# A change to a kernel

A Trainium2 kernel in raw Bass. Each change is traced through the code before it is run; then its result is given, and at the end why.

## The inputs

From the reference program:

~~~python
D_MODEL = 1024
BATCH = 1
SEQ = 512
DEPTH = 2
GRID_W = 64
CTX_LEN = 256
HEAD_DIM = 64
ROPE_BASE = 10000.0
NORM_EPS = 1e-6
BLOCK = 128
A_HEADS = 8
A_KV_HEADS = 2
A_GROUP = A_HEADS // A_KV_HEADS
A_WINDOW = 128
A_WIDTH = A_HEADS * HEAD_DIM
A_KV_WIDTH = A_KV_HEADS * HEAD_DIM
B_INNER = D_MODEL
B_HEAD_DIM = 64
B_HEADS = B_INNER // B_HEAD_DIM
B_GROUPS = 2
B_HPG = B_HEADS // B_GROUPS
B_STATE = 128
B_CONV = 5
B_CHUNK = 128
B_XBC = B_INNER + 2 * B_GROUPS * B_STATE
C_HEADS = D_MODEL // (2 * HEAD_DIM)
C_VDIM = 2 * HEAD_DIM
C_WIDTH = C_HEADS * C_VDIM
EVEN_SPLITS = (A_WIDTH, A_KV_WIDTH, A_KV_WIDTH, A_WIDTH, B_INNER, B_XBC, 2 * B_HEADS)
EVEN_IN = A_WIDTH + A_KV_WIDTH + A_KV_WIDTH + A_WIDTH + B_INNER + B_XBC + 2 * B_HEADS
EVEN_MIX = A_WIDTH + B_INNER
ODD_IN = 4 * C_WIDTH
N_EVEN = (DEPTH + 1) // 2
N_ODD = DEPTH // 2
kernel_name = 'hybrid_swa_ssd_diffattn_prefix_trunk'
~~~

The reference program's inputs, by name, type and shape:

~~~text
x: float32 [1, 512, 1024]
c: float32 [1, 1024]
ctx: float32 [1, 256, 1024]
c_ctx: float32 [1024]
mod_w: float32 [2, 1024, 3072]
mod_b: float32 [2, 3072]
norm_w: float32 [2, 1024]
ev_w_in: float32 [1, 1024, 3872]
ev_w_out: float32 [1, 1536, 1024]
ev_q_norm: float32 [1, 64]
ev_k_norm: float32 [1, 64]
ev_sink: float32 [1, 8]
ev_conv_w: float32 [1, 5, 1536]
ev_conv_b: float32 [1, 1536]
ev_dt_bias: float32 [1, 2, 16]
ev_a_log: float32 [1, 2, 16]
ev_d_skip: float32 [1, 16]
ev_ssm_norm: float32 [1, 1024]
od_w_in: float32 [1, 1024, 4096]
od_w_out: float32 [1, 1024, 1024]
od_q_norm: float32 [1, 64]
od_k_norm: float32 [1, 64]
od_lambda: float32 [1, 4, 64]
od_head_norm: float32 [1, 128]
~~~

## The kernel

This version passes the check below. Parts that the changes do not touch are left out, as marked.

~~~python
from contextlib import ExitStack
import math
import numpy as np
import concourse.bass as bass
from concourse import mybir
P = 128
D = 1024
KD = D // P
SEQ, CTX = 512, 256
NX, NC = SEQ // P, CTX // P
NT = NX + NC
TOK = SEQ + CTX
HD = 64
SLAB = 512
RING = 3
EPS = 1e-6
GRID_W = 64
ROPE_BASE = 10000.0
A_HEADS, A_KV = 8, 2
A_GROUP = A_HEADS // A_KV
A_W = A_HEADS * HD
A_KVW = A_KV * HD
B_HEADS, B_G, B_N = 16, 2, 128
B_INNER = D
TAPS = 5
XBC = B_INNER + 2 * B_G * B_N
FT = XBC // P
COL_Q, COL_K = 0, A_W
COL_V = COL_K + A_KVW
COL_GA = COL_V + A_KVW
COL_Z = COL_GA + A_W
COL_XBC = COL_Z + B_INNER
COL_DT = COL_XBC + XBC
KVDT = 2 * A_KVW + 2 * B_HEADS
EVEN_MIX = A_W + B_INNER
KM = EVEN_MIX // P
C_HEADS, C_V = 8, 128
LAMBDA_INIT = 0.8 - 0.6 * math.exp(-0.3)
SCALE = HD ** -0.5
NEG = -1e30
F32 = mybir.dt.float32
BF16 = mybir.dt.bfloat16
ALU = mybir.AluOpType
ACT = mybir.ActivationFunctionType
AXX = mybir.AxisListType.X
ROW_C, ROW_CC, ROW_NORM, ROW_MODB = 0, 8, 16, 32
ROWS1 = 64
ROW_TAP, ROW_CONVB, ROW_SSM, ROW_HEAD = 0, TAPS * FT, TAPS * FT + FT, TAPS * FT + FT + KD
ROWS2 = ROW_HEAD + 1
SEGS = (("x", 0, SEQ, NX), ("c", SEQ, CTX, NC))
def stages_layer0():
    st = [("params", 0), ("params", 1)]
    st += [("mod", 0, s) for s in range(4)]
    st += [("modcol", 0)]
    st += [("norm", 0, t) for t in range(NT)]
    st += [("trn", 0, k, s) for k in range(KD) for s in range(2)]
    conv_order = [8, 9, 10, 11, 0, 1, 2, 3, 4, 5, 6, 7]
    for n, f in enumerate(conv_order):
        st.append(("xbc", f, 0))
        if n >= 1:
            st.append(("silu", conv_order[n - 1]))
        st.append(("xbc", f, 1))
        if n >= 1 and conv_order[n - 1] not in (10, 11):
            st.append(("xtr", conv_order[n - 1]))
    st += [("kvdt", 0), ("silu", conv_order[-1]), ("kvdt", 1), ("xtr", conv_order[-1])]
    st += [("kvdt", t) for t in range(2, NT)]
    st += [("dt", 0), ("dt", 1)]
    fill = []
    fill += [("ga", f, s) for f in range(4) for s in range(2)]
    fill += [("mod", 0, 4), ("mod", 0, 5)] + [("mod", 1, s) for s in range(6)]
    steps = [(1, 5), (1, 4), (1, 3), (1, 2), (1, 1), (1, 0), (0, 4), (0, 5), (0, 0), (0, 1), (0, 2), (0, 3)]
    quads = [(d, c, q) for d, c in steps for q in (1, 0, 3, 2)]
    for n in range(len(quads) + 2):
        if n < len(quads):
            d, c, q = quads[n]
            if n % 4 == 0:
                st.append(("cb", d, c))
            st.append(("seg", d, c, q))
        if n >= 2:
            d, c, q = quads[n - 2]
            st.append(("intra", d, c, q))
            if q % 2 == 0:
                st.append(("ysum", d, c, q // 2))
        if n < len(quads) and n % 4 in (1, 2):
            st.append((("inter", "state")[n % 4 - 1],) + quads[n][:2])
        if n % 3 == 1 and fill:
            st.append(fill.pop(0))
    st += fill + [("xres",), ("gates", 0)]
    for t in range(NT):
        st += [("q", t)]
        if t >= 1:
            st += [("qtr", t - 1)]
    st.append(("qtr", NT - 1))
    att = [(t, g) for t in range(NT) for g in range(A_KV)]
    heads = [(t, g, i) for t, g in att for i in range(A_GROUP)]
    fill = [("z", t, n) for n in range(2) for t in range(NT)]
    for n in range(len(heads) + 1):
        if n < len(heads):
            st.append(("score",) + heads[n])
        if n >= 1:
            st.append(("ptr",) + heads[n - 1])
            if heads[n - 1][2] == A_GROUP - 1:
                st.append(("pv",) + heads[n - 1][:2])
        if n % 4 == 1 and fill:
            st.append(fill.pop(0))
    st += fill
    st += [("ynorm", t) for t in range(NT)]
    st += [("ytr", k, s) for k in range(KD) for s in range(2)]
    st += [("out0", n, t) for n in range(2) for t in range(NT)]
    return st
def stages_layer1():
    st = [("modcol", 1)]
    st += [("norm", 1, t) for t in range(NT)]
    st += [("trn", 1, k, s) for k in range(KD) for s in range(2)]
    st += [("k1", n, t) for n in range(2) for t in range(NT)]
    st += [("v1", n, t) for n in range(2) for t in range(NT)]
    st += [("q1", 0, t) for t in range(NX)]
    fill = [("g1", 0, t) for t in range(NX)] + [("q1", 1, t) for t in range(NX)] + [("g1", 1, t) for t in range(NX)]
    work = [(h, t) for h in range(C_HEADS) for t in range(NX)]
    for n in range(len(work) + 2):
        if n < len(work):
            h, t = work[n]
            if t == 0:
                st += [("hq", h), ("hk", h, 0), ("hk", h, 1)]
            st += [("sc1", h, t, 0), ("sc1", h, t, 1)]
        if 1 <= n <= len(work):
            st.append(("ptr1",) + work[n - 1])
        if n >= 2:
            st.append(("pv1",) + work[n - 2])
        if fill:
            st.append(fill.pop(0))
    st += fill + [("gates", 1)]
    st += [("hnorm", t) for t in range(NX)]
    st += [("otr", h) for h in range(C_HEADS)]
    st += [("out1", n, t) for n in range(2) for t in range(NX)]
    return st
STAGES = stages_layer0() + stages_layer1()
def count_stages():
    seen, out = {}, {}
    for s in STAGES:
        seen[s[0]] = seen.get(s[0], 0) + 1
        out[s] = seen[s[0]]
    return out, seen
AT, TOTAL = count_stages()
assert len(AT) == len(STAGES)
def at(*stage):
    return AT[stage]
UNIT_STAGES = ("params", "mod", "modcol", "trn", "xbc", "kvdt", "dt", "q", "ga", "z", "pv", "ytr", "out0",
               "k1", "v1", "q1", "g1", "hq", "hk", "pv1", "otr", "out1")
UNITS = [s for s in STAGES if s[0] in UNIT_STAGES]
UNIT = {s: n for n, s in enumerate(UNITS)}
def slabs_of(stage):
    kind = stage[0]
# ... lines 154 to 157 left out
    if kind in ("kvdt", "q", "ga"):
# ... lines 159 to 163 left out
    if kind in ("k1", "v1", "q1", "g1", "out1"):
        return [(kind, stage[1])]
    return []
SLABS, LAST_USE = [], {}
# ... lines 168 to 172 left out
SLAB_NO = {k: n for n, k in enumerate(SLABS)}
SLAB_DMAS = [2 if k == ("kvdt",) else 1 for k in SLABS]
def slab_landed(n):
    return 16 * sum(SLAB_DMAS[m] for m in range(n % RING, n + 1, RING))
def ordinal(kinds):
    return {s: n for n, s in enumerate([s for s in STAGES if s[0] in kinds])}
TR = ordinal(("xtr", "qtr"))
SEGU = ordinal(("cb", "seg"))
FIRST_STEP = ((1, NT - 1), (0, NX))
LAST_STEP = ((1, 0), (0, NX - 1))
STATEU = {}
# ... lines 184 to 187 left out
STEPS = [s[1:] for s in STAGES if s[0] == "cb"]
STEP = {s: n for n, s in enumerate(STEPS)}
SEG = ordinal(("seg",))
SCORE = ordinal(("score",))
SC1 = ordinal(("sc1",))
HEADU = ordinal(("q", "k1", "q1"))
HEADN = {s: n - NT for s, n in HEADU.items()}
GATE = ordinal(("ga", "z", "g1"))
GATES = list(GATE)
PVS = [s for s in STAGES if s[0] == "pv"]
PV1S = [s for s in STAGES if s[0] == "pv1"]
SEGS_ = list(SEG)
def rope_tables():
    n_freq = HD // 4
    tok = np.arange(SEQ)
    inv = (np.float32(ROPE_BASE) ** (-np.arange(n_freq, dtype=np.float32) / n_freq)).astype(np.float32)
    row = (tok // GRID_W).astype(np.float32)[:, None] * inv
    col = (tok % GRID_W).astype(np.float32)[:, None] * inv
    ang = np.concatenate([row, row, col, col], -1).astype(np.float32)
    cos, sin = np.cos(ang), np.sin(ang)
    sign = np.where((np.arange(HD) // n_freq) % 2 == 0, -1.0, 1.0).astype(np.float32)
    both = np.stack([cos, sin * sign])
    return np.ascontiguousarray(both.reshape(2, NX, P, HD).transpose(2, 0, 1, 3).reshape(P, 2 * NX * HD)
                                ).astype(np.float32)
def triangles():
    k, j = np.arange(P)[:, None], np.arange(P)[None, :]
    parts = [k == j, k <= j, k >= j, k > j, k < j]
    parts = [np.asarray(m, np.float32) for m in parts]
    parts += [np.where(j >= k, 0.0, NEG), np.where(j <= k, 0.0, NEG)]
    return np.ascontiguousarray(np.concatenate(parts, 1)).astype(np.float32)
def build(nc, ins, out):
# ... lines 219 to 222 left out
    mod_dram = nc.dram_tensor("mod_rows_dram", (2, 2, 3 * D), F32, kind="Internal").ap()
    with ExitStack() as ctx:
        def sb(name, width, dt=F32):
            return ctx.enter_context(nc.sbuf_tensor(name, [P, width], dt))[:, :]
        def sem(name):
            return ctx.enter_context(nc.semaphore(name))
        ps = ctx.enter_context(nc.psum_tensor("ps", [P, 8, 512], F32))[:, :, :]
        ring = sb("ring", RING * KD * SLAB)
        hT = sb("hT", KD * TOK).rearrange("p (k t) -> p k t", k=KD)
        xs_all = sb("xs_all", NT * D)
        y_all = sb("y_all", NT * D)
        POOL = 19456
        pool_mem = sb("pool_mem", POOL)
        def carve(start, width):
            assert start + width <= POOL, (start, width)
            return pool_mem[:, start:start + width]
# ... lines 239 to 255 left out
        ident, le, ge, gt, lt = (consts[:, n * P:(n + 1) * P] for n in range(5))
# ... lines 257 to 294 left out
        k1v = carve(0, NT * D).rearrange("p (t n) -> p t n", t=NT)
        q1v = carve(6144, NX * D).rearrange("p (t n) -> p t n", t=NX)
        g1v = carve(10240, NX * D).rearrange("p (t n) -> p t n", t=NX)
        L1 = 14336
        qpad = carve(L1, 2 * SEQ).rearrange("p (c t) -> p c t", c=2)
        kT1 = carve(L1 + 1024, TOK)
        probT1 = carve(L1 + 1792, 768).rearrange("p (b t) -> p b t", b=NT)
        sq1 = carve(L1 + 2560, 512)
        rope_a1, rope_b1 = carve(L1 + 3072, 512), carve(L1 + 3584, 512)
        rope_t1 = carve(L1 + 4096, 1024).rearrange("p (w a t d) -> p w a t d", w=2, a=2, t=NX)
        rope_raw1 = carve(0, 512).rearrange("p (a t d) -> p a t d", a=2, t=NX)
        gate_th1 = xs_all[:, NX * D + 1536:NX * D + 2048]
        prob1 = xs_all[:, NX * D:NX * D + 1536].rearrange("p (c n) -> p c n", c=2)
        gate_bc1, gate_b1 = carve(0, D), carve(D, D)
        res_tmp1 = carve(2 * D, 2 * 512).rearrange("p (r n) -> p r n", r=2)
        xin = xs_all.rearrange("p (t n) -> p t n", t=NT)
        xs = xin
        x1 = xin
        xhat = y_all.rearrange("p (t n) -> p t n", t=NT)
        yacc = xhat
        v1v = xhat
        junk = hT.rearrange("p k t -> p (k t)")[:, 0:D]
        junk1 = carve(7680, D)
        rows1 = carve(0, P)[0:ROWS1, :]
        rows2 = carve(P, P)[0:ROWS2, :]
# ... lines 320 to 322 left out
        ss_o, rs_o = stat[:, 60:92], stat[:, 92:124]
        rmax, rsum, rinv = stat[:, 124:132], stat[:, 132:140], stat[:, 140:148]
        nmax, esink = stat[:, 148:156], stat[:, 156:164]
# ... lines 326 to 332 left out
        unit_ready = sem("unit_ready")
# ... lines 334 to 350 left out
        gate_tanh, head_sq, head_ss, head_rstd, qk_ready = (sem(n) for n in (
            "gate_tanh", "head_sq", "head_ss", "head_rstd", "qk_ready"))
# ... lines 353 to 357 left out
        o_sq, o_rstd, o_ready, o_gated = sem("o_sq"), sem("o_rstd"), sem("o_ready"), sem("o_gated")
        sc_ready, nmax1, prob1_ready, a_ready, pt1_ready, pt1_done = (sem(n) for n in (
            "sc_ready", "nmax1", "prob1_ready", "a_ready", "pt1_ready", "pt1_done"))
# ... lines 361 to 364 left out
        def chained(eng, chain):
            n = [0]
            def link(instr):
                n[0] += 1
                instr.then_inc(chain, 1)
                eng.wait_ge(chain, n[0])
            return link
        def wait_unit(eng, stage):
            eng.wait_ge(unit_ready, UNIT[stage] + 1)
        def wait_done(eng, stage):
            n = UNIT[stage]
            eng.wait_ge(unit_done[n % 2], n // 2 + 1)
        def wait_done_upto(eng, stage):
            n = UNIT[stage]
            for m in (n - 1, n):
                eng.wait_ge(unit_done[m % 2], m // 2 + 1)
        def bank_of(stage):
            return ps[:, UNIT[stage] % 2, :]
        def done_sem(stage):
            return unit_done[UNIT[stage] % 2]
        def pair(n):
            b = 2 + 2 * (n % 2)
            return ps[:, b:b + 2, :].rearrange("p b n -> p (b n)")
        pt_bank = ps[:, 6:8, :].rearrange("p b n -> p (b n)")
        def slab_ap(key):
            n = SLAB_NO[key]
            k = 6 if key[0] == "out0" else KD
            return ring[:, (n % RING) * KD * SLAB:(n % RING) * KD * SLAB + k * SLAB].rearrange(
                "p (k n) -> p k n", k=k)
# ... lines 394 to 412 left out
        def local_tiles(t):
            return [] if t >= NX else list(range(max(0, t - 1), min(NX - 1, t + 1) + 1))
# ... lines 415 to 454 left out
        def _(pe):
            def begin(stage):
                n = UNIT[stage]
                if n >= 2:
                    pe.wait_ge(unit_done[n % 2], n // 2)
                return ps[:, n % 2, :]
            def slabs(stage):
                for key in slabs_of(stage):
                    n = SLAB_NO[key]
                    pe.wait_ge(slab_in[n % RING], slab_landed(n))
                return [slab_ap(key) for key in slabs_of(stage)]
            def project(stage, width, lhs_of, rhs_of, count):
                bank = begin(stage)
                for k in range(count):
                    mm = pe.matmul(bank[:, 0:width], lhs_of(k), rhs_of(k), start=(k == 0), stop=(k == count - 1))
                mm.then_inc(unit_ready, 1)
            def token_major(stage, t, width=SLAB):
                (w,) = slabs(stage)
                project(stage, width, lambda k: hT[:, k, t * P:(t + 1) * P], lambda k: w[:, k, 0:width], KD)
            def feature_major(stage, f, s):
                (w,) = slabs(stage)
                _, first, count, _ = SEGS[s]
                project(stage, count, lambda k: w[:, k, f * P:(f + 1) * P],
                        lambda k: hT[:, k, first:first + count], KD)
            def turn(stage, blocks):
                bank = begin(stage)
                for j, b in enumerate(blocks):
                    mm = pe.transpose(bank[:, j * P:(j + 1) * P], b, ident)
                mm.then_inc(unit_ready, 1)
            for stage in STAGES:
# ... lines 485 to 506 left out
                    pe.wait_ge(xhat_ready, at("norm", layer, first // P + tiles - 1))
# ... lines 508 to 623 left out
                elif kind == "ptr":
# ... lines 625 to 630 left out
                    for j in range(nb):
                        mm = pe.transpose(pt_bank[:, j * P:(j + 1) * P], prob[:, n % 2, (6 - nb + j) * P:(7 - nb + j) * P],
                                          ident)
                    mm.then_inc(pt_ready, 1)
                elif kind == "pv":
                    t, g = a
                    pe.wait_ge(pt_done, SCORE[("score", t, g, A_GROUP - 1)] + 1)
                    tiles = local_tiles(t) + [NX, NX + 1]
                    bank = begin(stage)
                    for j, kt in enumerate(tiles):
                        mm = pe.matmul(bank, vdup[:, kt, g, :, :], probT[:, j, :, :], start=(j == 0),
                                       stop=(j == len(tiles) - 1))
                    mm.then_inc(unit_ready, 1)
                elif kind == "ytr":
                    k, s = a
                    _, first, _, tiles = SEGS[s]
                    pe.wait_ge(y_ready, at("ynorm", first // P + tiles - 1))
                    turn(stage, [yacc[:, first // P + j, k * P:(k + 1) * P] for j in range(tiles)])
                elif kind == "out0":
# ... lines 650 to 660 left out
                elif kind == "hq":
                    h = a[0]
                    pe.wait_ge(qk_ready, NT + HEADN[("q1", h // 4, NX - 1)] + 1)
                    turn(stage, [q1v[:, t, h * P:(h + 1) * P] for t in range(NX)])
                elif kind == "hk":
                    h, s = a
                    pe.wait_ge(qk_ready, NT + HEADN[("k1", 1, NT - 1)] + 1)
                    turn(stage, [k1v[:, t, h * P:(h + 1) * P] for t in (range(NX) if s == 0 else range(NX, NT))])
                elif kind == "sc1":
                    h, t, c = a
                    n = SC1[stage]
                    if n == 0:
                        pe.wait_ge(prob_ready, len(SCORE))
                    if n >= 2:
                        pe.wait_ge(prob1_ready, n - 1)
# ... lines 676 to 679 left out
                    for lo, hi in ((0, 512), (512, TOK)):
                        mm = pe.matmul(pair(n)[:, lo:hi], qpad[:, c, t * P:(t + 1) * P], kT1[:, lo:hi],
                                       start=True, stop=True)
                    mm.then_inc(sc_ready, 1)
                elif kind == "ptr1":
                    n = at(*stage) - 1
                    if n == 0:
                        pe.wait_ge(pt_done, len(SCORE))
                    else:
                        pe.wait_ge(pt1_done, n)
                    pe.wait_ge(a_ready, n + 1)
                    for j in range(NT):
                        mm = pe.transpose(pt_bank[:, j * P:(j + 1) * P], prob1[:, 0, j * P:(j + 1) * P], ident)
                    mm.then_inc(pt1_ready, 1)
                elif kind == "pv1":
                    h, t = a
                    pe.wait_ge(pt1_done, at(*stage))
                    if stage == ("pv1", 0, 0):
                        wait_done_upto(pe, ("v1", 1, NT - 1))
                    bank = begin(stage)
                    for j in range(NT):
                        mm = pe.matmul(bank[:, 0:P], probT1[:, j, :], v1v[:, j, h * P:(h + 1) * P],
                                       start=(j == 0), stop=(j == NT - 1))
                    mm.then_inc(unit_ready, 1)
                elif kind == "otr":
                    pe.wait_ge(o_ready, NX)
                    turn(stage, [g1v[:, t, a[0] * P:(a[0] + 1) * P] for t in range(NX)])
                elif kind == "out1":
                    if a == (0, 0):
                        wait_done_upto(pe, ("otr", C_HEADS - 1))
                    token_major(stage, a[1])
        @block.vector
        def _(dve):
            link = chained(dve, dve_chain)
            V = nc.vector
            def ropes(src, groups, wtab, wrow, token_tile, ta, tb):
                v = src.rearrange("p (h d) -> p h d", d=HD)
                a = ta[:, 0:groups * HD].rearrange("p (h d) -> p h d", d=HD)
# ... lines 718 to 733 left out
            def gain_tables(tab, raw, wq, wk):
                for w, row in ((0, wq), (1, wk)):
                    V.tensor_tensor(tab[:, w, 0, :, :], raw[:, 0, :, :],
                                    row.unsqueeze(1).to_broadcast([P, NX, HD]), ALU.mult)
                    m = row.rearrange("p (a b j) -> p a b j", a=2, b=2)
                    for half in range(2):
                        for b in range(2):
                            at_ = slice((2 * half + b) * 16, (2 * half + b + 1) * 16)
                            last = V.tensor_tensor(tab[:, w, 1, :, at_], raw[:, 1, :, at_],
                                                   m[:, half, 1 - b, :].unsqueeze(1).to_broadcast([P, NX, 16]),
                                                   ALU.mult)
                link(last)
            V.memset(ones, 1.0)
            V.memset(neg_half, -0.5).then_inc(pool_start, 1)
            dve.wait_ge(const_in, 32)
            V.tensor_copy(identb, ident).then_inc(edges_ready, 1)
            V.tensor_copy(edges[:, P:3 * P], edges_f32).then_inc(edges_ready, 1)
            for stage in STAGES:
                kind, a = stage[0], stage[1:]
                if kind == "params":
# ... lines 754 to 757 left out
                    if a[0] == 0:
                        dve.wait_ge(tanh_c, 1)
                        link(V.scalar_tensor_tensor(out=silu_c, in0=silu_c, scalar=1.0, in1=vec1[:, 0:16],
                                                    op0=ALU.add, op1=ALU.mult))
                        V.tensor_scalar(silu_c, silu_c, 0.5, None, ALU.mult).then_inc(silu_c_ready, 1)
                    else:
                        link(V.tensor_scalar(halftap, vec2[:, 0:ROW_SSM], 0.5, None, ALU.mult))
# ... lines 765 to 768 left out
                elif kind == "modcol":
# ... lines 770 to 772 left out
                    V.tensor_tensor(cols, bank_of(stage)[:, 0:32].rearrange("p (r n) -> p r n", r=2),
                                    vec1[:, ROW_MODB + 16 * layer:ROW_MODB + 16 * (layer + 1)].unsqueeze(1)
                                    .to_broadcast([P, 2, 16]), ALU.add).then_inc(done_sem(stage), 1)
                    wait_done(dve, stage)
                    gains = gain_cols.rearrange("p (r n) -> p r n", r=2)
                    V.scalar_tensor_tensor(
                        out=gains, in0=cols[:, :, 8:16], scalar=1.0,
                        in1=vec1[:, ROW_NORM + 8 * layer:ROW_NORM + 8 * (layer + 1)].unsqueeze(1)
                        .to_broadcast([P, 2, 8]), op0=ALU.add, op1=ALU.mult).then_inc(cols_ready, 1)
                elif kind == "norm":
                    layer, t = a
                    dve.wait_ge(rstd_ready, at(*stage))
                    V.tensor_scalar(xhat[:, t, :], xin[:, t, :], rs_x[:, layer * NT + t:layer * NT + t + 1], None,
                                    ALU.mult).then_inc(xhat_ready, 1)
# ... lines 787 to 901 left out
                elif kind == "ysum":
# ... lines 903 to 906 left out
                    if (d, c) in FIRST_STEP:
                        dve.wait_ge(xdt_ready, step + 1)
                        V.tensor_tensor(part, part, ps[:, 5 + g, :], ALU.add).then_inc(intra_done, 1)
                    else:
                        V.tensor_tensor(y_in[:, g, :], y_in[:, g, :], ps[:, 5 + g, :], ALU.add
# ... lines 912 to 923 left out
                elif kind in ("q", "k1", "q1"):
# ... lines 925 to 932 left out
                    if stage == ("k1", 0, 0):
# ... lines 934 to 940 left out
                        link(V.tensor_tensor(l4[:, :, 0, :], l4[:, :, 0, :], l4[:, :, 1, :], ALU.mult))
                        V.tensor_reduce(lam_e[:, 0:2], l4[:, :, 0, :], AXX, ALU.add).then_inc(lam_ready, 1)
                    sq = (qk_sq if kind == "q" else sq1)[:, 0:groups * HD]
                    if n >= 1:
                        dve.wait_ge(qk_ready, n)
                    dve.wait_ge(head_sq, n + 1)
                    V.tensor_reduce(ss_h[:, 0:groups], sq.rearrange("p (h d) -> p h d", d=HD), AXX, ALU.add
# ... lines 948 to 968 left out
                    V.tensor_tensor(buf.rearrange("p (h d) -> p h d", d=HD),
                                    ta[:, 0:groups * HD].rearrange("p (h d) -> p h d", d=HD),
                                    rs_h[:, first:first + groups].unsqueeze(2).to_broadcast([P, groups, HD]), ALU.mult
                                    ).then_inc(qk_ready, 1)
                elif kind in ("score", "sc1"):
                    if kind == "score":
# ... lines 975 to 978 left out
                        r = n % 8
                        link(V.tensor_reduce(rmax[:, r:r + 1], pair(n)[:, first:768], AXX, ALU.max))
                        h = 4 * g + i
                        V.tensor_scalar(nmax[:, r:r + 1], rmax[:, r:r + 1], -SCALE, nsink[:, h:h + 1],
                                        ALU.mult, ALU.min).then_inc(nmax_ready, 1)
                    else:
                        n = SC1[stage]
                        dve.wait_ge(sc_ready, n + 1)
                        r = n % 8
                        link(V.tensor_reduce(rmax[:, r:r + 1], pair(n)[:, 0:TOK], AXX, ALU.max))
                        V.tensor_scalar(nmax[:, r:r + 1], rmax[:, r:r + 1], -SCALE, None, ALU.mult
                                        ).then_inc(nmax1, 1)
                elif kind == "ptr":
                    t, g, i = a
                    n = SCORE[("score",) + a]
                    r, first = n % 8, 512 - len(local_tiles(t)) * P
                    dve.wait_ge(prob_ready, n + 1)
                    link(V.tensor_scalar(rinv[:, r:r + 1], rsum[:, r:r + 1], esink[:, r:r + 1], 2.0, ALU.add, ALU.mult))
                    link(V.reciprocal(rinv[:, r:r + 1], rinv[:, r:r + 1]))
                    V.tensor_scalar(prob[:, n % 2, first:768], prob[:, n % 2, first:768], rinv[:, r:r + 1], None,
                                    ALU.mult).then_inc(probn_ready, 1)
                elif kind == "pv":
                    t, g = a
                    wait_unit(dve, stage)
                    src = bank_of(stage).rearrange("p (j u t) -> p u j t", u=2, t=P)
# ... lines 1004 to 1008 left out
                elif kind == "z":
# ... lines 1010 to 1012 left out
                    V.scalar_tensor_tensor(out=zg, in0=gate_thz[:, n % 2, :], scalar=1.0, in1=bank_of(stage),
                                           op0=ALU.add, op1=ALU.mult).then_inc(done_sem(stage), 1)
                    wait_done(dve, stage)
                    part = yacc[:, t, n_ * SLAB:(n_ + 1) * SLAB]
# ... lines 1017 to 1036 left out
                elif kind in ("out0", "out1"):
# ... lines 1038 to 1047 left out
                        dve.wait_ge(x1_ready if kind == "out0" else out_ready, u - 1)
                    V.tensor_tensor(tmp, bank_of(stage), gate, ALU.mult).then_inc(done_sem(stage), 1)
                    wait_done(dve, stage)
                    part = x1[:, t, n * SLAB:(n + 1) * SLAB]
                    V.tensor_tensor(part, part, tmp, ALU.add).then_inc(x1_ready if kind == "out0" else out_ready, 1)
                elif kind == "g1":
                    n_, t = a
                    n = GATE[stage]
                    dve.wait_ge(gate_tanh, n + 1)
                    V.scalar_tensor_tensor(out=g1v[:, t, n_ * SLAB:(n_ + 1) * SLAB], in0=gate_th1, scalar=1.0,
                                           in1=bank_of(stage), op0=ALU.add, op1=ALU.mult
                                           ).then_inc(done_sem(stage), 1)
                elif kind == "ptr1":
                    h, t = a
                    n = at(*stage) - 1
                    if n == 0:
                        dve.wait_ge(lam_exp, 1)
                        link(V.tensor_tensor(neg_lam, lam_e[:, 3:4], lam_e[:, 2:3], ALU.subtract))
                        link(V.tensor_scalar(neg_lam, neg_lam, -LAMBDA_INIT, None, ALU.add))
                    dve.wait_ge(prob1_ready, 2 * n + 2)
                    r = (2 * n) % 8
                    link(V.reciprocal(rinv[:, r:r + 2], rsum[:, r:r + 2]))
                    link(V.tensor_tensor(rinv[:, r + 1:r + 2], rinv[:, r + 1:r + 2], neg_lam, ALU.mult))
                    link(V.tensor_scalar(prob1[:, 1, :], prob1[:, 1, :], rinv[:, r + 1:r + 2], None, ALU.mult))
                    V.scalar_tensor_tensor(out=prob1[:, 0, :], in0=prob1[:, 0, :], scalar=rinv[:, r:r + 1],
                                           in1=prob1[:, 1, :], op0=ALU.mult, op1=ALU.add).then_inc(a_ready, 1)
                elif kind == "pv1":
                    h, t = a
                    dve.wait_ge(o_sq, at(*stage))
                    if h % 4 == 0:
                        wait_done(dve, ("g1", h // 4, t))
                    part = g1v[:, t, h * P:(h + 1) * P]
                    V.tensor_tensor(part, bank_of(stage)[:, 0:P], part, ALU.mult).then_inc(done_sem(stage), 1)
                elif kind == "hnorm":
                    t = a[0]
                    dve.wait_ge(o_rstd, t + 1)
                    wait_done_upto(dve, ("pv1", C_HEADS - 1, NX - 1))
                    g3 = g1v[:, t, :].rearrange("p (h d) -> p h d", h=C_HEADS)
                    V.tensor_tensor(g3, g3, rs_o[:, t * 8:(t + 1) * 8].unsqueeze(2).to_broadcast([P, C_HEADS, P]),
                                    ALU.mult).then_inc(o_ready, 1)
                elif kind == "otr":
                    h = a[0]
                    if h % 2 == 0:
                        wait_unit(dve, stage)
                        V.tensor_scalar(hT[:, h, 0:SEQ], bank_of(stage), head_gain, None, ALU.mult
                                        ).then_inc(done_sem(stage), 1)
        @block.scalar
        def _(act):
            link = chained(act, act_chain)
            A = nc.scalar
            for stage in STAGES:
                kind, a = stage[0], stage[1:]
                if kind == "params" and a[0] == 0:
                    wait_done(act, stage)
                    A.activation(silu_c, vec1[:, 0:16], ACT.Tanh, scale=0.5).then_inc(tanh_c, 1)
                elif kind == "mod":
                    layer, s = a
# ... lines 1105 to 1112 left out
                elif kind == "modcol":
                    layer = a[0]
                    act.wait_ge(mod_stored, 16 * at("mod", layer, 3 if layer == 0 else 5))
                    act.dma_start(mod_blk, mod_dram[layer, :, 0:2 * D].rearrange("r (k p) -> r k p", p=P)
                                  ).then_inc(mod_rows, 16)
                elif kind == "norm":
# ... lines 1119 to 1121 left out
                    else:
                        act.wait_ge(x1_ready, at("out0", 1, t))
                    if at(*stage) > 1:
                        act.wait_ge(sq_ready, at(*stage) - 1)
                    A.activation(junk if layer == 0 else junk1, xin[:, t, :], ACT.Square, accum_out=ss_x[:, layer * NT + t:layer * NT + t + 1]
                                 ).then_inc(sq_ready, 1)
                elif kind == "trn":
                    layer, k, s = a
                    if s == 1:
                        act.wait_ge(cols_ready, at("modcol", layer))
                        wait_unit(act, stage)
                        A.activation(hT[:, k, SEQ:TOK], bank_of(stage)[:, 0:CTX], ACT.Identity,
# ... lines 1134 to 1157 left out
                elif kind == "dt":
                    if a[0] == 0:
                        v, e, u, w, m, n_ = (dt_tmp[:, j, :] for j in range(6))
                        act.wait_ge(dt_dve, 1)
                        A.activation(e, n_, ACT.Exp).then_inc(dt_exp, 1)
                        act.wait_ge(dt_dve, 2)
                        A.activation(m, m, ACT.Ln).then_inc(dt_exp, 1)
                        A.activation(alog, alog, ACT.Exp).then_inc(dt_exp, 1)
                        wait_unit(act, stage)
                        A.activation(decay, bank_of(stage)[:, 0:384], ACT.Exp).then_inc(done_sem(stage), 1)
                    else:
                        wait_unit(act, stage)
# ... lines 1170 to 1214 left out
                elif kind == "score":
# ... lines 1216 to 1220 left out
                    A.activation(prob[:, n % 2, first:768], pair(n)[:, first:768], ACT.Exp, bias=nmax[:, r:r + 1],
                                 scale=SCALE, accum_out=rsum[:, r:r + 1]).then_inc(prob_ready, 1)
                elif kind == "ptr":
                    t, g, i = a
# ... lines 1225 to 1232 left out
                elif kind == "ynorm":
# ... lines 1234 to 1237 left out
                    else:
                        act.wait_ge(pt_done, len(SCORE))
                        wait_unit(act, PVS[-1])
                    A.activation(prob_junk, yacc[:, t, :], ACT.Square, scale=0.5, accum_out=ss_y[:, t:t + 1]
                                 ).then_inc(y_sq, 1)
                elif kind == "ytr":
                    k, s = a
                    if s == 1:
                        wait_unit(act, stage)
                        A.activation(hT[:, k, SEQ:TOK], bank_of(stage)[:, 0:CTX], ACT.Copy,
                                     scale=vec2[:, ROW_SSM + k:ROW_SSM + k + 1]).then_inc(done_sem(stage), 1)
                elif kind == "xres":
                    act.wait_ge(xdt_ready, len(STEPS))
                    act.wait_ge(xw_ready, len(STEPS) - 2)
                    for t in range(NT):
                        src = x_in[t * P:(t + 1) * P, :] if t < NX else ctx_in[(t - NX) * P:(t - NX + 1) * P, :]
                        act.dma_start(xin[:, t, :], src).then_inc(xres_in, 16)
                elif kind == "gates":
                    layer = a[0]
                    act.wait_ge(mod_stored, 16 * at("mod", 1, 5))
                    if layer == 0:
                        act.wait_ge(st_done, len(STATEU))
                        act.wait_ge(seg_done[0], len([s for s in SEGU.values() if s % 2 == 0]))
                        act.wait_ge(seg_done[1], len([s for s in SEGU.values() if s % 2 == 1]))
                        for r in range(2):
                            act.dma_start(gate_bc[:, r, :], mod_dram[0, r, 2 * D:3 * D].partition_broadcast(P)
# ... lines 1264 to 1267 left out
                    else:
                        wait_unit(act, ("hk", C_HEADS - 1, 1))
                        act.dma_start(gate_bc1, mod_dram[1, 0, 2 * D:3 * D].partition_broadcast(P)
                                      ).then_inc(gate1_in, 16)
# ... lines 1272 to 1286 left out
                        A.copy(kT1[:, lo:hi], bank[:, 0:hi - lo]).then_inc(done_sem(stage), 1)
                elif kind == "v1":
                    if a == (0, 0):
                        act.wait_ge(lam_ready, 1)
                        A.activation(lam_e[:, 2:4], lam_e[:, 0:2], ACT.Exp).then_inc(lam_exp, 1)
                    wait_unit(act, stage)
                    A.copy(v1v[:, a[1], a[0] * SLAB:(a[0] + 1) * SLAB], bank_of(stage)).then_inc(done_sem(stage), 1)
                elif kind == "sc1":
                    h, t, c = a
                    n = SC1[stage]
                    r = n % 8
                    act.wait_ge(nmax1, n + 1)
                    if n >= 2:
                        act.wait_ge(pt1_ready, n // 2)
                    A.activation(prob1[:, c, :], pair(n)[:, 0:TOK], ACT.Exp, bias=nmax[:, r:r + 1], scale=SCALE,
                                 accum_out=rsum[:, r:r + 1]).then_inc(prob1_ready, 1)
                elif kind == "ptr1":
                    n = at(*stage) - 1
                    act.wait_ge(pt1_ready, n + 1)
                    if n >= 1:
                        wait_unit(act, PV1S[n - 1])
                    A.copy(probT1, pt_bank[:, 0:TOK].rearrange("p (b t) -> p b t", b=NT)).then_inc(pt1_done, 1)
                elif kind == "pv1":
                    h, t = a
                    wait_unit(act, stage)
                    if at(*stage) > 1:
                        act.wait_ge(o_sq, at(*stage) - 1)
                    A.activation(le, bank_of(stage)[:, 0:P], ACT.Square,
                                 accum_out=ss_o[:, t * 8 + h:t * 8 + h + 1]).then_inc(o_sq, 1)
                elif kind == "otr":
                    h = a[0]
                    if h % 2 == 1:
                        wait_unit(act, stage)
                        A.activation(hT[:, h, 0:SEQ], bank_of(stage), ACT.Copy, scale=head_gain
                                     ).then_inc(done_sem(stage), 1)
                if stage == ("norm", 1, NT - 1):
                    act.dma_start(rope_raw1.rearrange("p a t d -> p (a t d)"), ins["rope"]).then_inc(rope1_in, 16)
                    act.dma_start(lam_p, ins["od_lambda"][0].rearrange("a d -> (a d)").partition_broadcast(P)
                                  ).then_inc(lam_in, 16)
        @block.gpsimd
        def _(pool):
            link = chained(pool, pool_chain)
            G = nc.gpsimd
            for t in range(NT):
                src = x_in[t * P:(t + 1) * P, :] if t < NX else ctx_in[(t - NX) * P:(t - NX + 1) * P, :]
                pool.dma_start(xin[:, t, :], src).then_inc(x_in_s[t], 16)
            for dst, src in ((qkw[:, 0:64], ins["ev_q_norm"][0]), (qkw[:, 64:128], ins["ev_k_norm"][0]),
                             (qkw[:, 128:192], ins["od_q_norm"][0]), (qkw[:, 192:256], ins["od_k_norm"][0]),
                             (sink, ins["ev_sink"][0]), (dtb, ins["ev_dt_bias"][0].rearrange("a h -> (a h)")),
                             (alog, ins["ev_a_log"][0].rearrange("a h -> (a h)")), (dskip, ins["ev_d_skip"][0])):
                pool.dma_start(dst, src.partition_broadcast(P)).then_inc(bc_in, 16)
            pool.wait_ge(pool_start, 1)
            def inverse_root(dst, src, count):
                link(G.tensor_scalar(dst, src, 1.0 / count, EPS, ALU.mult, ALU.add))
                return G.tensor_tensor(dst, dst, neg_half[:, 0:dst.shape[1]], ALU.pow)
            for stage in STAGES:
                kind, a = stage[0], stage[1:]
                if kind == "norm":
                    n = a[0] * NT + a[1]
                    pool.wait_ge(sq_ready, at(*stage))
                    inverse_root(rs_x[:, n:n + 1], ss_x[:, n:n + 1], D).then_inc(rstd_ready, 1)
                elif kind in ("q", "k1", "q1"):
                    n = HEADU[stage]
                    groups = 10 if kind == "q" else 8
                    pool.wait_ge(head_ss, n + 1)
                    if n >= 1:
                        pool.wait_ge(qk_ready, n)
                    inverse_root(rs_h[:, 0:groups], ss_h[:, 0:groups], HD).then_inc(head_rstd, 1)
                elif kind == "ynorm":
                    t = a[0]
                    pool.wait_ge(y_sq, t + 1)
                    inverse_root(rs_y[:, t:t + 1], ss_y[:, t:t + 1], B_INNER).then_inc(y_rstd, 1)
                elif kind == "hnorm":
                    t = a[0]
                    pool.wait_ge(o_sq, TOTAL["pv1"])
                    inverse_root(rs_o[:, t * 8:(t + 1) * 8], ss_o[:, t * 8:(t + 1) * 8], C_V).then_inc(o_rstd, 1)
                elif kind == "cb":
                    d, c = a
                    step = STEP[a]
                    if step == 0:
                        pool.wait_ge(tr_done, sum(1 for s in TR if s[0] == "xtr"))
                        wait_done_upto(pool, ("dt", 1))
                        pool.wait_ge(dta_ready, 1)
                    if step >= 2:
                        pool.wait_ge(intra_ready, 4 * (step - 1))
                    x3 = xs[:, c, :].rearrange("p (h d) -> p h d", h=B_HEADS)
                    cut = slice(c * 16, (c + 1) * 16)
                    dt_c = dt_v[:, d * 96:(d + 1) * 96][:, cut].unsqueeze(2).to_broadcast([P, B_HEADS, HD])
# ... lines 1375 to 1380 left out
                    if a not in LAST_STEP:
                        n = STATEU.get(("state",) + STEPS[step - 1] + (1,)) if step else None
                        if n is not None:
                            pool.wait_ge(st_ready, n + 1)
                        pool.wait_ge(xdt_ready, step + 1)
                        G.tensor_tensor(xw.rearrange("p (h d) -> p h d", h=B_HEADS), xd, we, ALU.mult
                                        ).then_inc(xw_ready, 1)
                elif kind == "seg":
                    d, c, q = a
                    n = SEG[stage]
                    if n >= 2:
                        pool.wait_ge(seg_ready, SEGU[SEGS_[n - 2]] + 1)
                    first = d * 96 + c * 16 + 4 * q
                    G.tensor_tensor(tri_v[:, n % 2, :].rearrange("p (h t) -> p h t", h=4),
# ... lines 1395 to 1397 left out
_INS = ["x", "c", "ctx", "c_ctx", "mod_w", "mod_b", "norm_w", "ev_w_in", "ev_w_out", "ev_q_norm", "ev_k_norm",
        "ev_sink", "ev_conv_w", "ev_conv_b", "ev_dt_bias", "ev_a_log", "ev_d_skip", "ev_ssm_norm", "od_w_in",
        "od_w_out", "od_q_norm", "od_k_norm", "od_lambda", "od_head_norm"]
def kernel(**inputs):
# ... lines 1402 to 1410 left out
    for name, a in data.items():
        arrays[f"in_{name}_dram"] = a
        aps[name] = nc.dram_tensor(f"in_{name}_dram", a.shape, _mybir.dt.from_np(a.dtype), kind="ExternalInput").ap()
    out = nc.dram_tensor("out_0_dram", (1, SEQ, D), _mybir.dt.float32, kind="ExternalOutput").ap()
# ... lines 1415 to 1418 left out
~~~

## The check

Each version is built for the chip and then run in the instruction-level simulator with its race detector on. The run must end, and the outputs must be finite and agree with the reference within bounds. A version can fail by a data race, a semaphore race, a deadlock, NaN or inf, wrong values, a read of memory that it has not written, or a refusal by the build. The simulator fills memory that was never written with NaN and refuses most reads of bytes that still belong to an earlier tile.

## Change 1, to the kernel above

~~~diff
--- before.py
+++ after.py
@@ -49,10 +49,10 @@
 ROWS2 = ROW_HEAD + 1
 SEGS = (("x", 0, SEQ, NX), ("c", SEQ, CTX, NC))
 def stages_layer0():
-    st = [("params", 0), ("params", 1)]
-    st += [("mod", 0, s) for s in range(4)]
+    st = [("params", 0), ("params", 1), ("mod", 0, 0)]
+    st += [("norm", 0, t) for t in range(NT)]
+    st += [("mod", 0, s) for s in range(1, 4)]
     st += [("modcol", 0)]
-    st += [("norm", 0, t) for t in range(NT)]
     st += [("trn", 0, k, s) for k in range(KD) for s in range(2)]
     conv_order = [8, 9, 10, 11, 0, 1, 2, 3, 4, 5, 6, 7]
     for n, f in enumerate(conv_order):
@@ -86,21 +86,24 @@
         if n % 3 == 1 and fill:
             st.append(fill.pop(0))
     st += fill + [("xres",), ("gates", 0)]
+    gates_z = [("z", t, n) for n in range(2) for t in range(NT)]
     for t in range(NT):
         st += [("q", t)]
-        if t >= 1:
-            st += [("qtr", t - 1)]
-    st.append(("qtr", NT - 1))
+        if t >= 2:
+            st += [("qtr", t - 2)]
+    st += [("qtr", NT - 2), gates_z.pop(0), ("qtr", NT - 1)]
     att = [(t, g) for t in range(NT) for g in range(A_KV)]
     heads = [(t, g, i) for t, g in att for i in range(A_GROUP)]
-    fill = [("z", t, n) for n in range(2) for t in range(NT)]
-    for n in range(len(heads) + 1):
+    fill = gates_z
+    for n in range(len(heads) + 2):
+        if n >= 2:
+            st.append(("ptr",) + heads[n - 2])
         if n < len(heads):
             st.append(("score",) + heads[n])
-        if n >= 1:
-            st.append(("ptr",) + heads[n - 1])
-            if heads[n - 1][2] == A_GROUP - 1:
-                st.append(("pv",) + heads[n - 1][:2])
+        if 1 <= n <= len(heads):
+            st.append(("pnorm",) + heads[n - 1])
+        if n >= 2 and heads[n - 2][2] == A_GROUP - 1:
+            st.append(("pv",) + heads[n - 2][:2])
         if n % 4 == 1 and fill:
             st.append(fill.pop(0))
     st += fill
@@ -114,24 +117,32 @@
     st += [("trn", 1, k, s) for k in range(KD) for s in range(2)]
     st += [("k1", n, t) for n in range(2) for t in range(NT)]
     st += [("v1", n, t) for n in range(2) for t in range(NT)]
-    st += [("q1", 0, t) for t in range(NX)]
-    fill = [("g1", 0, t) for t in range(NX)] + [("q1", 1, t) for t in range(NX)] + [("g1", 1, t) for t in range(NX)]
+    st += [("q1", n, t) for n in range(2) for t in range(NX)]
+    fill = [("g1", n, t) for n in range(2) for t in range(NX)]
     work = [(h, t) for h in range(C_HEADS) for t in range(NX)]
+    late = []
     for n in range(len(work) + 2):
+        if n >= 2:
+            st.append(("ptr1",) + work[n - 2])
         if n < len(work):
             h, t = work[n]
             if t == 0:
                 st += [("hq", h), ("hk", h, 0), ("hk", h, 1)]
             st += [("sc1", h, t, 0), ("sc1", h, t, 1)]
         if 1 <= n <= len(work):
-            st.append(("ptr1",) + work[n - 1])
+            st.append(("comb1",) + work[n - 1])
+        if fill:
+            st.append(fill.pop(0))
         if n >= 2:
             st.append(("pv1",) + work[n - 2])
-        if fill:
-            st.append(fill.pop(0))
-    st += fill + [("gates", 1)]
-    st += [("hnorm", t) for t in range(NX)]
-    st += [("otr", h) for h in range(C_HEADS)]
+            if late:
+                st.append(late.pop(0))
+            if work[n - 2][1] == NX - 1:
+                st.append(("hnorm", work[n - 2][0]))
+                late.append(("otr", work[n - 2][0]))
+            if work[n - 2] == (C_HEADS - 1, 1):
+                st.append(("gates", 1))
+    st += late
     st += [("out1", n, t) for n in range(2) for t in range(NX)]
     return st
 STAGES = stages_layer0() + stages_layer1()
@@ -304,7 +315,8 @@
         rope_t1 = carve(L1 + 4096, 1024).rearrange("p (w a t d) -> p w a t d", w=2, a=2, t=NX)
         rope_raw1 = carve(0, 512).rearrange("p (a t d) -> p a t d", a=2, t=NX)
         gate_th1 = xs_all[:, NX * D + 1536:NX * D + 2048]
-        prob1 = xs_all[:, NX * D:NX * D + 1536].rearrange("p (c n) -> p c n", c=2)
+        prob1 = [m.rearrange("p (c n) -> p c n", c=2)
+                 for m in (xs_all[:, NX * D:NX * D + 1536], carve(L1 + 2560, 1536))]
         gate_bc1, gate_b1 = carve(0, D), carve(D, D)
         res_tmp1 = carve(2 * D, 2 * 512).rearrange("p (r n) -> p r n", r=2)
         xin = xs_all.rearrange("p (t n) -> p t n", t=NT)
@@ -689,7 +701,7 @@
                         pe.wait_ge(pt1_done, n)
                     pe.wait_ge(a_ready, n + 1)
                     for j in range(NT):
-                        mm = pe.transpose(pt_bank[:, j * P:(j + 1) * P], prob1[:, 0, j * P:(j + 1) * P], ident)
+                        mm = pe.transpose(pt_bank[:, j * P:(j + 1) * P], prob1[n % 2][:, 0, j * P:(j + 1) * P], ident)
                     mm.then_inc(pt1_ready, 1)
                 elif kind == "pv1":
                     h, t = a
@@ -702,7 +714,7 @@
                                        start=(j == 0), stop=(j == NT - 1))
                     mm.then_inc(unit_ready, 1)
                 elif kind == "otr":
-                    pe.wait_ge(o_ready, NX)
+                    pe.wait_ge(o_ready, a[0] + 1)
                     turn(stage, [g1v[:, t, a[0] * P:(a[0] + 1) * P] for t in range(NX)])
                 elif kind == "out1":
                     if a == (0, 0):
@@ -988,7 +1000,7 @@
                         link(V.tensor_reduce(rmax[:, r:r + 1], pair(n)[:, 0:TOK], AXX, ALU.max))
                         V.tensor_scalar(nmax[:, r:r + 1], rmax[:, r:r + 1], -SCALE, None, ALU.mult
                                         ).then_inc(nmax1, 1)
-                elif kind == "ptr":
+                elif kind == "pnorm":
                     t, g, i = a
                     n = SCORE[("score",) + a]
                     r, first = n % 8, 512 - len(local_tiles(t)) * P
@@ -1057,7 +1069,7 @@
                     V.scalar_tensor_tensor(out=g1v[:, t, n_ * SLAB:(n_ + 1) * SLAB], in0=gate_th1, scalar=1.0,
                                            in1=bank_of(stage), op0=ALU.add, op1=ALU.mult
                                            ).then_inc(done_sem(stage), 1)
-                elif kind == "ptr1":
+                elif kind == "comb1":
                     h, t = a
                     n = at(*stage) - 1
                     if n == 0:
@@ -1068,9 +1080,10 @@
                     r = (2 * n) % 8
                     link(V.reciprocal(rinv[:, r:r + 2], rsum[:, r:r + 2]))
                     link(V.tensor_tensor(rinv[:, r + 1:r + 2], rinv[:, r + 1:r + 2], neg_lam, ALU.mult))
-                    link(V.tensor_scalar(prob1[:, 1, :], prob1[:, 1, :], rinv[:, r + 1:r + 2], None, ALU.mult))
-                    V.scalar_tensor_tensor(out=prob1[:, 0, :], in0=prob1[:, 0, :], scalar=rinv[:, r:r + 1],
-                                           in1=prob1[:, 1, :], op0=ALU.mult, op1=ALU.add).then_inc(a_ready, 1)
+                    p0, p1 = prob1[n % 2][:, 0, :], prob1[n % 2][:, 1, :]
+                    link(V.tensor_scalar(p1, p1, rinv[:, r + 1:r + 2], None, ALU.mult))
+                    V.scalar_tensor_tensor(out=p0, in0=p0, scalar=rinv[:, r:r + 1], in1=p1,
+                                           op0=ALU.mult, op1=ALU.add).then_inc(a_ready, 1)
                 elif kind == "pv1":
                     h, t = a
                     dve.wait_ge(o_sq, at(*stage))
@@ -1079,11 +1092,12 @@
                     part = g1v[:, t, h * P:(h + 1) * P]
                     V.tensor_tensor(part, bank_of(stage)[:, 0:P], part, ALU.mult).then_inc(done_sem(stage), 1)
                 elif kind == "hnorm":
-                    t = a[0]
-                    dve.wait_ge(o_rstd, t + 1)
-                    wait_done_upto(dve, ("pv1", C_HEADS - 1, NX - 1))
-                    g3 = g1v[:, t, :].rearrange("p (h d) -> p h d", h=C_HEADS)
-                    V.tensor_tensor(g3, g3, rs_o[:, t * 8:(t + 1) * 8].unsqueeze(2).to_broadcast([P, C_HEADS, P]),
+                    h = a[0]
+                    dve.wait_ge(o_rstd, h + 1)
+                    for tile in range(NX):
+                        wait_done(dve, ("pv1", h, tile))
+                    g3 = g1v[:, :, h * P:(h + 1) * P]
+                    V.tensor_tensor(g3, g3, rs_o[:, h * NX:(h + 1) * NX].unsqueeze(2).to_broadcast([P, NX, P]),
                                     ALU.mult).then_inc(o_ready, 1)
                 elif kind == "otr":
                     h = a[0]
@@ -1296,9 +1310,11 @@
                     n = SC1[stage]
                     r = n % 8
                     act.wait_ge(nmax1, n + 1)
-                    if n >= 2:
-                        act.wait_ge(pt1_ready, n // 2)
-                    A.activation(prob1[:, c, :], pair(n)[:, 0:TOK], ACT.Exp, bias=nmax[:, r:r + 1], scale=SCALE,
+                    if n < 4:
+                        act.wait_ge(qk_ready, len(HEADU))
+                    else:
+                        act.wait_ge(pt1_ready, n // 2 - 1)
+                    A.activation(prob1[(n // 2) % 2][:, c, :], pair(n)[:, 0:TOK], ACT.Exp, bias=nmax[:, r:r + 1], scale=SCALE,
                                  accum_out=rsum[:, r:r + 1]).then_inc(prob1_ready, 1)
                 elif kind == "ptr1":
                     n = at(*stage) - 1
@@ -1312,7 +1328,7 @@
                     if at(*stage) > 1:
                         act.wait_ge(o_sq, at(*stage) - 1)
                     A.activation(le, bank_of(stage)[:, 0:P], ACT.Square,
-                                 accum_out=ss_o[:, t * 8 + h:t * 8 + h + 1]).then_inc(o_sq, 1)
+                                 accum_out=ss_o[:, h * NX + t:h * NX + t + 1]).then_inc(o_sq, 1)
                 elif kind == "otr":
                     h = a[0]
                     if h % 2 == 1:
@@ -1357,9 +1373,9 @@
                     pool.wait_ge(y_sq, t + 1)
                     inverse_root(rs_y[:, t:t + 1], ss_y[:, t:t + 1], B_INNER).then_inc(y_rstd, 1)
                 elif kind == "hnorm":
-                    t = a[0]
-                    pool.wait_ge(o_sq, TOTAL["pv1"])
-                    inverse_root(rs_o[:, t * 8:(t + 1) * 8], ss_o[:, t * 8:(t + 1) * 8], C_V).then_inc(o_rstd, 1)
+                    h = a[0]
+                    pool.wait_ge(o_sq, at("pv1", h, NX - 1))
+                    inverse_root(rs_o[:, h * NX:(h + 1) * NX], ss_o[:, h * NX:(h + 1) * NX], C_V).then_inc(o_rstd, 1)
                 elif kind == "cb":
                     d, c = a
                     step = STEP[a]
~~~

### Trace

**Step 1. The diff in order.**
- `stages_layer0`: the six `norm` stages move between `mod 0,0` and `mod 0,1`.
- `qtr` lags `q` by two, and one `z` stage goes before the last `qtr`.
- The attention loop becomes `ptr` n-2, `score` n, `pnorm` n-1, `pv` n-2. The trip count grows to `len(heads) + 2`.
- `stages_layer1`: both `q1` halves come first. `fill` holds only the 8 `g1` stages. The loop is `ptr1` n-2, heads, `sc1` n, `comb1` n-1, one fill, `pv1` n-2, one late `otr`, then `hnorm` and `gates`.
- `prob1` becomes two buffers, the second at `carve(L1 + 2560, 1536)`.
- PE: `ptr1` picks a buffer, and `otr` waits `o_ready >= a[0] + 1`.
- DVE: `ptr` becomes `pnorm`, `ptr1` becomes `comb1`, and `hnorm` works per head.
- ACT: `sc1` gets new waits and a buffer choice, and `pv1` gets new `ss_o` columns.
- Pool: `hnorm` works per head.

**Step 2. Early norms.** Layer 0 `norm` on ACT writes `junk`, which is `hT`. The first `hT` results come from `trn`, whose PE part waits `xhat_ready`. That count follows `rstd_ready`, which follows `sq_ready`, so the junk writes are finished by then. The `mod` bodies on ACT are left out (1105-1112), but nothing printed ties them to `norm`.

**Step 3. Layer 0 attention.** Could `score` n and `ptr` n-2 wait on each other?
- PE trip 2: `ptr` 0 needs DVE `pnorm` 0, issued in trip 1 behind DVE `score` 1. That in turn needs PE `score` 1, issued in trip 1. No cycle there.
- `pnorm` n waits `prob_ready >= n + 1`, met by the ACT exp of the same index.
- `pv` for a group comes after its fourth `ptr` and before the next group's first `ptr`, as `probT` needs. PE waits `pt_done` at `SCORE + 1`.
- The ACT waits before `prob[:, n % 2]` is reused (1216-1220) are left out, as are the `q`/`qtr` buffer waits.

**Step 4. Second `prob1` buffer.** L1 is 14336, so the carve covers columns 16896 to 18432, inside 19456. It covers `sq1` (16896-17408), `rope_a1` (17408-17920) and `rope_b1` (17920-18432), and ends where `rope_t1` starts. `len(HEADU)` is 6 + 12 + 8 = 26. For n < 4 ACT waits `qk_ready >= 26`, so every `q1` has finished with the scratch. All `q1` stages now precede `sc1` on every engine, hence this wait can be met.

**Step 5. Reuse of `prob1`.** `sc1` n = 4 writes buffer 0 again and waits `pt1_ready >= 1`, the transpose of pair 0. n = 7 writes buffer 1 and waits 2, pair 1. n = 63 waits 30, pair 29, with the same parity as 31. PE issues `ptr1` p-2 before `sc1` p, so ACT is not starved. DVE's reads of `p0` and `p1` precede `a_ready`, which precedes the transpose. The slots `rsum[(2n) % 8]` recur after four pairs, and the combine lags by one.

**Step 6. PE order in layer 1.** PE `ptr1` n waits `pt1_done >= n` and `a_ready >= n + 1`. `comb1` n sits one trip earlier on DVE. `probT1` is overwritten by ACT only after `wait_unit(PV1S[n - 1])`. These close.

**Step 7. Per-head norm.** `ss_o[:, h*4 + t]` spans 0 to 31 in the 32-column slice. Pool waits `o_sq >= 4h + 4`. DVE waits `o_rstd >= h + 1` and the four `pv1` completions before it scales `g1v[:, :, h*P:(h+1)*P]`, shape [128, 4, 128], matching the broadcast. The first `otr` needs `o_ready >= 1`, one increment per head.

**Step 8. Where `otr` writes.** DVE (even h) and ACT (odd h) write `hT[:, h, 0:SEQ]`. Formerly `otr` followed every `g1`. Is any reader of the layer 1 `hT` left once the first `otr` runs? `g1` is token-major and reads `hT[:, k, t*P:(t+1)*P]` for all k from 0 to 7. The fill has 8 entries, one popped per trip:
- n = 0..3: `g1 (0,0..3)`; n = 4: `(1,0)`; n = 5: `(1,1)`; n = 6: `(1,2)`; n = 7: `(1,3)`.

`pv1 (0,3)` is work[3], at n = 5; that trip appends `hnorm 0` and puts `otr 0` in `late`. At n = 6 the tail is `g1 (1,2)`, `pv1 (1,0)`, `otr 0`. At n = 7 come `ptr1`, `sc1`, `comb1`, then `g1 (1,3)`. So `g1 (1,3)` reads `hT[:, 0, 384:512]` after `otr 0` has been issued, and `otr 0` overwrites exactly those bytes.

**Step 9. Is there an order between the two?** The units in a row are `pv1 (1,0)` = u, `otr 0` = u+1, `g1 (1,3)` = u+2. In `begin`, unit u+2 waits `unit_done[n % 2]` for unit u, that is `pv1 (1,0)`. `otr 0` has the other parity. The PE waits between them are:
- `ptr1` of pair 5: `pt1_done >= 5` and `a_ready >= 6`. `comb1` 5 is on DVE in trip 6, before `otr 0`.
- `sc1` n = 14 and 15: `prob1_ready >= 13` and `14`. ACT's exps 12 and 13 belong to trip 6, and their `nmax1` comes from DVE before `otr 0`.

The left-out lines 676-679 belong to `sc1`, which for work 7 = (1, 3) uses `qpad` and `kT1`, already in use since t = 0. The slab wait concerns the ring alone. Nothing printed makes PE wait for DVE's `otr 0` evacuation. In the other direction, DVE's `otr 0` waits only `wait_unit` for u+1, not u+2. Read and write are unordered.

**Step 10. Consequence in values.** If DVE writes first, column block k = 0 of tile 3 holds attention output in place of the normed input, and the gates of heads 4 to 7 there are wrong. If PE reads first, the numbers are right. Either way the conflict is an unordered pair. The next `otr 1` is at n = 10, after the last `g1`, so only this one collides.

**Step 11. `gates 1`.** It follows `pv1 (7,1)` at n = 31 and waits unit `hk (7,1)`, issued at n = 28, before loading over `k1v`. That read is finished.

**Step 12. Weighing.** The buffers, the `sc1` waits and the per-head norm close. The early `otr 0` against `g1 (1,3)` on `hT[:, 0, 384:512]` has no semaphore between DVE's write and PE's read. A race detector is expected to report it; wrong values are the second reading, should timing alone decide. The forecast is a data race.

Verdict before the run: it fails with a data race (chance of passing: 4 in 100).

### Result

The version failed with a data race.

~~~text
RaceCondition: Single-core race (core 0)
WRITE(hT) without proper synchronization with prior op READ(hT) which is PE instruction #2018, but this WRITE is only synchronized with PE instructions through #2007.
Prior Instruction I-3086 :  PE Matmult wait:S[unit_done1]>=98 out=[dt.float32@ps_set+512:[[4096, 128], [1, 512]]] in=[dt.float32@ring_set+4096:[[12288, 128], [1, 512]], dt.float32@hT_set+384:[[6144, 128], [1, 128]]] start_tensor_calc=True stop_tensor_calc=False tile_size=(128, 128) tile_position=(0, 0) 
Current Instruction I-5913 : DVE TensorScalarPtr wait:S[unit_ready]>=197 out=[dt.float32@hT_set:[[6144, 128], [1, 512]]] in=[dt.float32@ps_set:[[4096, 128], [1, 512]], dt.float32@stat_set+184:[[192, 128], [1, 1]]] op0=AluOpType.mult reverse0=False op1=AluOpType.bypass reverse1=False apply_transpose=False is_tensor_scalar_addr=False is_scalar_tensor_tensor=False is_tensor_tensor_scan=False negate_second_output=False  update:S[unit_done0]++1
~~~

## Trying a fix

Steps 8 and 9 found this. The READ, PE #2018, is `g1 (1,3)` for k = 0 at `hT_set+384`. The WRITE, I-5913, is DVE's `otr 0`; its `unit_ready>=197` covers unit 196 only, while the read is unit 197. `otr 0` has to follow the last `g1`.

~~~diff
--- before.py
+++ after.py
@@ -136,5 +136,5 @@
         if n >= 2:
             st.append(("pv1",) + work[n - 2])
-            if late:
+            if late and not fill:
                 st.append(late.pop(0))
             if work[n - 2][1] == NX - 1:
~~~

In trip 6 `fill` still holds `g1 (1,3)`, so `otr 0` moves to trip 7, behind it. Its `wait_unit` then covers every `g1` read, and later heads keep their places. `late` never holds two entries, and `hnorm 0` stays in trip 5, so `o_ready` can be met. Only two neighbouring units are affected in the order. A second fault in the unreached tail, at `gates 1` or `out1`, is the main remaining risk. Chance of passing: 88 in 100.

The patched version passed the check.

The pass confirms that placing `otr 0` behind `g1 (1,3)` cures the fault; no chip ran it. "covers unit 196 only" should say units 0 to 196. "Only two neighbouring units are affected" is wrong: `g1 (1,3)`, `pv1 (1,1)` and `otr 0` all change places. `otr 0` comes one trip later, and the rest of the change stays. A DVE wait for `g1 (1,3)` before the write would serve too (not run).

## Why change 1 failed

The rule comes from the code: `hT` may not be overwritten before its last projection has read it. Before the change every `otr` stood after every `g1`, so the evacuation's `wait_unit` counted past all gate reads.

A chip is exposed too: the Trainium skill's architecture overview calls engines independent and unsynchronised access to the same memory a real hazard. If DVE wins, the gate product takes attention output (not run).

The trace in hindsight. Steps 8 and 9 decided it, by the fill count and the parity of the wait in `begin`, and both hold.

Recounted: 26 head stages, columns 16896 to 18432, `pt1_ready` waits of 1, 2 and 30, and `otr 1` at n = 10 against the last `g1` at n = 7.

Step 2 credits the PE wait with too much: for `s = 0` of `trn` it counts only norms 0 to 3. ACT takes only `s = 1`; if DVE writes the `s = 0` half, as its left-out lines must show, its own six `norm` stages come first and order the junk writes of norms 4 and 5.

Steps 2 and 3 rested partly on left-out `mod`, `qtr` and `score` lines. The patched version keeps those parts and passed, which settles them for the simulator only. The same holds for the second `prob1` buffer and the early `gates 1` of steps 4, 5 and 11.

To carry over. When a stage that overwrites a shared buffer is moved into an interleaved schedule, find the trip in which the last reader of the old contents is popped, and check that the write is ordered after that read, here by a wait that counts past the reader.
